# A change to a kernel

A Trainium2 kernel in Tile for eight cores. Each change is traced through the code before it is run; then its result is given, and at the end why.

## The inputs

From the reference program:

~~~python
D_MODEL = 1024
BATCH = 1
SEQ = 1024
DEPTH = 1
HEAD_DIM = 64
ROPE_THETA = 10000.0
EPS = 1e-6
ATTN_SCALE = HEAD_DIM ** -0.5
Q_BLOCK = 128
DSA_HEADS = 8
DSA_Q_RANK = 256
DSA_KV_RANK = 128
IDX_HEADS = 8
IDX_DIM = 64
IDX_SCALE = IDX_HEADS ** -0.5 * IDX_DIM ** -0.5
DSA_TOPK_MAX = 256
NSA_HEADS = 8
NSA_KV_HEADS = 2
NSA_GROUP = NSA_HEADS // NSA_KV_HEADS
CMP_BLOCK = 32
CMP_STRIDE = 16
SLC_BLOCK = 64
SLC_COUNT = 16
WINDOW = 512
FORCE_BONUS = 1e4
MIX_WIDTH = DSA_HEADS * HEAD_DIM + NSA_HEADS * HEAD_DIM
IN_SIZES = (DSA_Q_RANK, DSA_KV_RANK, IDX_DIM, IDX_HEADS,
            NSA_HEADS * HEAD_DIM, 3 * 2 * NSA_KV_HEADS * HEAD_DIM, NSA_HEADS * 3)
IN_WIDTH = sum(IN_SIZES)
MEM_LEN = 256
XATTN_HEADS = 4
XATTN_HEAD_DIM = 128
D_FF = 4 * D_MODEL
kernel_name = "hybrid_dsa_nsa_memory_block"
~~~

The reference program's inputs, by name, type and shape, before any split over the cores:

~~~text
x: bfloat16 [1, 1024, 1024]
mem: bfloat16 [1, 256, 1024]
norm1_g: bfloat16 [1, 1024]
w_in: bfloat16 [1, 1024, 1760]
dsa_cq_g: bfloat16 [1, 256]
dsa_ckv_g: bfloat16 [1, 128]
w_dsa_uq: bfloat16 [1, 256, 512]
w_dsa_ukv: bfloat16 [1, 128, 128]
w_idx_q: bfloat16 [1, 256, 512]
idx_k_ln_g: bfloat16 [1, 64]
idx_k_ln_b: bfloat16 [1, 64]
dsa_qn_g: bfloat16 [1, 64]
dsa_kn_g: bfloat16 [1, 64]
nsa_cmp_pe: bfloat16 [1, 2, 32, 64]
w_nsa_cmp: bfloat16 [1, 2, 32, 64, 64]
nsa_qn_g: bfloat16 [1, 64]
nsa_kn_g: bfloat16 [1, 3, 64]
w_out: bfloat16 [1, 1024, 1024]
norm2_g: bfloat16 [1, 1024]
mem_norm_g: bfloat16 [1, 1024]
w_xq: bfloat16 [1, 1024, 512]
w_xk: bfloat16 [1, 1024, 512]
w_xv: bfloat16 [1, 1024, 512]
xq_norm_g: bfloat16 [1, 128]
xk_norm_g: bfloat16 [1, 128]
w_xo: bfloat16 [1, 512, 1024]
norm3_g: bfloat16 [1, 1024]
w_ff_in: bfloat16 [1, 1024, 4096]
w_ff_out: bfloat16 [1, 4096, 1024]
~~~

## The kernel

This version passes the check below. Parts that the changes do not touch are left out, as marked.

~~~python
import numpy as np
import concourse.bass as bass
import concourse.tile as tile
from concourse import mybir
F32 = mybir.dt.float32
F16 = mybir.dt.float16
BF16 = mybir.dt.bfloat16
ALU = mybir.AluOpType
ACT = mybir.ActivationFunctionType
AX = mybir.AxisListType
NEG = -1.0e30
EPS = 1e-6
NITER = 12
NWARM = 8
ALLC = [list(range(8))]
def input_shard_spec():
    return {
        "mem": (None, "hbm", None),
        "w_xk": (None, None, ("core_a", "core_b")),
        "w_xv": (None, None, ("core_a", "core_b")),
    }
def _bf16(a):
    import ml_dtypes
    return np.ascontiguousarray(a, dtype=np.float32).astype(ml_dtypes.bfloat16)
def _tables():
    inv = (10000.0 ** (-np.arange(32) / 32)).astype(np.float32)
    def cs(pos):
        ang = pos.astype(np.float32)[:, None] * inv[None]
        c, s = np.cos(ang), np.sin(ang)
        return np.concatenate([c, c, -s, s], -1).astype(np.float32)
    i = np.arange(128)
    rope = np.stack([cs(8 * i + c) for c in range(8)])
# ... lines 33 to 59 left out
    sharedf = np.concatenate([np.eye(128, dtype=np.float32), ropec, np.broadcast_to(255.0 - np.arange(9, dtype=np.float32), (128, 9))], -1)
    return rope, _bf16(core), _bf16(shared), sharedf
def kernel(tc, ins, outs):
    nc = tc.nc
# ... lines 64 to 70 left out
    V, S, G, T, Y = nc.vector, nc.scalar, nc.gpsimd, nc.tensor, nc.sync
# ... lines 72 to 75 left out
    with tc.sbuf_pool(name="pp", bufs=1) as pp, tc.psum_pool(name="ps", bufs=1) as ps:
        cnt = [0]
        def P(shape, dt, name, pool=pp, tag=None, bufs=1):
            cnt[0] += 1
            return pool.tile(shape, dt, name=f"{name}_{cnt[0]}", tag=tag or f"{name}_{cnt[0]}", bufs=bufs)
        def PS(n, dt=F32, tag="a", bufs=2):
            cnt[0] += 1
            return ps.tile([128, n], dt, name=f"ps{tag}_{cnt[0]}", tag=f"ps{tag}", bufs=bufs)
        def row_bc(dst, ap1d, n, eng):
            eng.dma_start(out=dst, in_=ap1d.rearrange("(o n) -> o n", o=1).broadcast_to([128, n]))
# ... lines 86 to 99 left out
        MKV = P([128, 8, 256], F16, "MKV")
        xg = P([128, 2, 128], BF16, "xg")
        epsc = P([128, 1], F32, "epsc")
        V.memset(epsc[:], EPS)
        def rstd_of(ss, n, dim, pool, name, parts=128, newton=False):
            r = P([128, n], F32, name + "r", pool)
            if not newton:
                S.activation(r[0:parts], ss, ACT.Ln, scale=1.0 / dim, bias=epsc[0:parts])
                S.activation(r[0:parts], r[0:parts], ACT.Exp, scale=-0.5)
                return r
            a = P([128, n], F32, name + "a", pool)
            V.tensor_scalar(a[:], ss, 1.0 / dim, EPS, op0=ALU.mult, op1=ALU.add)
            l = P([128, n], F32, name + "l", pool)
            S.activation(l[:], a[:], ACT.Ln)
            S.activation(r[:], l[:], ACT.Exp, scale=-0.5)
            y2 = P([128, n], F32, name + "y2", pool)
            V.tensor_tensor(y2[:], r[:], r[:], op=ALU.mult)
            V.tensor_tensor(y2[:], y2[:], a[:], op=ALU.mult)
            V.tensor_scalar(y2[:], y2[:], -0.5, 1.5, op0=ALU.mult, op1=ALU.add)
            V.tensor_tensor(r[:], r[:], y2[:], op=ALU.mult)
            return r
        pb_cm = tc.sbuf_pool(name="pb", bufs=1)
        pb = pb_cm.__enter__()
# ... lines 123 to 130 left out
        S.dma_start(out=idb[:], in_=shared_d[:, 2048:2176])
        def w_in_load(a, b):
            Y.dma_start(out=w_in[:, :, a:b], in_=w["w_in"][:, a:b].rearrange("(k p) n -> p k n", p=128))
# ... lines 134 to 145 left out
        def gld(slot, ap1d, n=64):
            row_bc(hg[:, slot:slot + n // 64, :].rearrange("p a b -> p (a b)"), ap1d, n, G)
# ... lines 148 to 197 left out
        def x_tr(i, row, hf):
            xtp[i, hf] = PS(512, BF16, "a")
            for k in range(4):
                kk = 4 * hf + k
                T.transpose(xtp[i, hf][:, k * 128:(k + 1) * 128], row[:, kk * 128:(kk + 1) * 128], idb[:])
            S.copy(xT[i][:, 4 * hf:4 * hf + 4, :].rearrange("p a b -> p (a b)"), xtp[i, hf][:])
        for hf in range(2):
            V.tensor_tensor(xhr[:, halves[hf]], x_sb[:, halves[hf]], g1[:, halves[hf]], op=ALU.mult)
# ... lines 206 to 213 left out
        pj = [PS(512, F32, "p", 4) for _ in range(4)]
        def proj_mm(ci, hls=(0, 1), ks=range(8)):
            a, b = chunks[ci]
            for hl in hls:
                for k in ks:
                    T.matmul(pj[ci][:, 0:b - a], xT[hl][:, k, :], w_in[:, k, a:b], start=(k == 0 and hl == 0), stop=(k == 7 and hl == 1))
        def proj_evac(ci, act):
            a, b = chunks[ci]
            if act:
                S.activation(proj[:, a:b], pj[ci][:, 0:b - a], ACT.Copy, scale=rs1[:, 0:1])
            else:
                V.tensor_scalar(proj[:, a:b], pj[ci][:, 0:b - a], rs1[:, 0:1], None, op0=ALU.mult)
        kvn = proj[:, 968:1736].rearrange("p (b k g d) -> p b k g d", b=3, k=2, g=2)
        def rope_apply(dst, src, n, eng, table, parts=128):
            c2 = table[0:parts, 0:64].unsqueeze(1).broadcast_to([parts, n, 64])
            en = "g" if eng is G else "v"
            t1 = P([128, n, 64], F32, "rp1", ap, tag=f"rp1{en}_{n}")
            t2 = P([128, n, 64], F32, "rp2", ap, tag=f"rp2{en}_{n}")
            eng.tensor_tensor(t1[0:parts], src, c2, op=ALU.mult)
            for half in range(2):
                s = table[0:parts, 64 + 32 * half:96 + 32 * half].unsqueeze(1).broadcast_to([parts, n, 32])
                eng.tensor_tensor(t2[0:parts, :, 32 * half:32 * half + 32], src[:, :, 32 - 32 * half:64 - 32 * half], s, op=ALU.mult)
            eng.tensor_tensor(dst, t1[0:parts], t2[0:parts], op=ALU.add)
        khl = P([128, 9, 2, 64], F16, "khl", ap)
        ktl = P([128, 10, 128], F16, "ktl", ap)
        KI = P([128, 8, 128], F16, "KI", ap)
        KR = P([128, 8, 5, 128], F16, "KR", ap)
        VG = P([128, 8, 5, 65], F16, "VG", pb)
        CP = P([128, 8, 256], F32, "CP", tag="wxB")
        KB = P([128, 5, 8, 8, 16], F16, "KB", pb)
        KBv = KB[:].rearrange("p s k r q -> p s (k r q)")
        KIv = P([128, 8, 8, 16], F16, "KIv", pb, tag="KIv")
        cgm = tc.collective(replica_groups=ALLC, shared_outs=[KI[:], KR[:], CP[0:63], VG[:]], sems=4)
# ... lines 247 to 268 left out
        proj_mm(0, (1,))
        proj_evac(0, False)
        S.activation(j2[:], proj[:, 0:256], ACT.Square, accum_out=st[:, 0:1])
        S.activation(j3[:], proj[:, 256:384], ACT.Square, accum_out=st[:, 1:2])
# ... lines 273 to 295 left out
        ccl = P([128, 3, 128], F16, "ccl", ap)
        S.copy(cch[:].rearrange("p a b -> p (a b)"), ccp[:, 0:384])
        V.tensor_tensor(ccl[:].rearrange("p a b -> p (a b)"), ccp[:, 0:384], cch[:].rearrange("p a b -> p (a b)"), op=ALU.subtract)
        G.tensor_copy(khl[:, 6:8, 0, :], kvn[:, 0, 0])
# ... lines 300 to 321 left out
        def q_proj(j):
            qp = PS(512, F32, "p", 4)
            n_ = 0
            for t in (cch, ccl):
                for k in range(2):
                    T.matmul(qp[:], t[:, k, :], w_uq[:, k, j * 512:(j + 1) * 512], start=(n_ == 0), stop=(n_ == 3))
                    n_ += 1
            return qp[:].rearrange("p (h d) -> p h d", h=8)
        def q_hilo(j, src, eng, hicopy):
            rope_apply(qr_[j], src, 8, eng, rope)
            hicopy(qh_[j][0], qr_[j].unsqueeze(2).broadcast_to([128, 8, 2, 64]))
            eng.tensor_tensor(qh_[j][1], qr_[j], qh_[j][0][:, :, 0], op=ALU.subtract)
        def q_tr(j, evs, tag="p", nb=4):
            pair = []
            for hl in range(2):
                tp = PS(1024, F16, tag, nb)
                n_ = 64 if hl else 128
                for h in range(8):
                    T.transpose(tp[0:n_, h * 128:(h + 1) * 128], qh_[j][1][:, h] if hl else qh_[j][0][:, h].rearrange("p a b -> p (a b)"), id16[:])
                dst = P([128, 8, 8, 16], F16, f"qT{j}{hl}", pb, tag=f"qT{j}{hl}")
                evs[hl](dst[0:n_], tp[0:n_].rearrange("p (h b q) -> p b h q", h=8, b=8))
                pair.append(dst[:].rearrange("p b h q -> p b (h q)"))
            qT[j] = pair
        qi_ps = q_proj(0)
        kvp = PS(512, F32, "p", 4)
        T.matmul(kvp[:, 0:128], cch[:, 2, :], w_ukv[:], start=True, stop=False)
        T.matmul(kvp[:, 0:128], ccl[:, 2, :], w_ukv[:], start=False, stop=True)
        kir = P([128, 1, 64], F32, "kir", ap, tag="kir")
        rope_apply(kir[:], ki[:], 1, G, rope)
# ... lines 351 to 358 left out
        for s_ in range(2):
            T.transpose(ktp2[:, s_ * 128:(s_ + 1) * 128], khl[:, 6 + s_].rearrange("p a b -> p (a b)"), id16[:])
            T.transpose(ktp2[0:64, (2 + s_) * 128:(3 + s_) * 128], khl[:, 8, s_], id16[:])
        S.copy(ktl[:, 6:8].rearrange("p a b -> p (a b)"), ktp2[:, 0:256])
        S.copy(ktl[0:64, 8:10].rearrange("p a b -> p (a b)"), ktp2[0:64, 256:512])
        proj_mm(3, (0,))
        rope_apply(qr_[0], qi_ps, 8, V, rope)
# ... lines 366 to 370 left out
        T.transpose(ktp0[:, 0:128], khl[:, 5].rearrange("p a b -> p (a b)"), id16[:])
        S.copy(ktl[:, 5], ktp0[:, 0:128])
        i0 = cg_.remote_dma_broadcast_einops(KI[:], ktl[:, 5, :], remote_sem=s0, repeat="R p f -> S p R f")
        cg_.wait_inc(s0, i0, acquire=[KI[:]])
# ... lines 375 to 387 left out
        T.transpose(pep[0:64, 0:8], pe_r[:], idb[0:8, 0:8])
        S.copy(peT[:], pep[0:64, 0:8])
        S.copy(kvs[:], kvp[:, 0:128])
        kx = kvn[:, 1:3, 0]
        kss = P([128, 5], F32, "kss", ap)
        kh4 = kh[:, 0:4].rearrange("p (a b) d -> p a b d", a=2)
        S.activation(khs[:, 0:4].rearrange("p (a b) d -> p a b d", a=2), kx, ACT.Square)
        S.activation(khs[:, 4], kvs[:, 0:64], ACT.Square)
        q_tr(0, [S.copy, V.tensor_copy], "a", 2)
        cst = PS(512, F32, "p", 4)
        for kv in range(2):
            for j in range(4):
                T.matmul(cst[0:1, kv * 64:(kv + 1) * 64], peT[:, kv * 4 + j:kv * 4 + j + 1], wcmp[0:64, kv, j, :], start=(j == 0), stop=(j == 3))
        csb = P([1, 2, 2, 64], F32, "csb", ap)
        S.copy(csb[:], cst[0:1, 0:128].rearrange("p (k d) -> p k d", k=2).unsqueeze(2).broadcast_to([1, 2, 2, 64]))
        G.tensor_tensor(selw[:], rept, wq[:].unsqueeze(2).broadcast_to([128, 8, 128]), op=ALU.mult)
        V.tensor_reduce(kss[:], khs, axis=AX.X, op=ALU.add)
# ... lines 405 to 410 left out
        def ix_qk(b):
            nk = 128 * (b + 1)
            sp = PS(1024, F32, "a")
            rl = P([128, 1024], F32, "rl", pb, tag="rl", bufs=2)
            for c0 in range(0, nk, 512):
                c1 = min(nk, c0 + 512)
                T.matmul(sp[:, c0:c1], qT[0][0][:, b, :], KIf[:, c0:c1], start=True, stop=False)
                T.matmul(sp[:, c0:c1], qT[0][1][0:64, b, :], KIf[0:64, c0:c1], start=False, stop=True)
            S.activation(rl[:, 0:nk], sp[:, 0:nk], ACT.Relu)
            rls[b] = rl
        def ix_sum(b):
            nk = 128 * (b + 1)
            for c0 in range(0, nk, 512):
                c1 = min(nk, c0 + 512)
                T.matmul(scp[c0 // 512][:, 0:c1 - c0], selw[:, b, :], rls[b][:, c0:c1], start=(b == 7), stop=(b == c0 // 128), skip_group_check=True)
        scp = [PS(512, F32, "p", 4) for _ in range(2)]
        ix_qk(7)
        ix_qk(6)
        cp = PS(512, F32, "p", 4)
        T.matmul(cp[0:63, 0:256], ones1[:, 0:63], csb[:].rearrange("p a b c -> p (a b c)"), start=True, stop=False, skip_group_check=True)
        for kv in range(2):
            for g in range(2):
                for j in range(4):
                    o_ = cp[0:63, kv * 128 + g * 64:kv * 128 + g * 64 + 64]
                    if kv == 0:
                        T.matmul(o_, ktl[:, 6 + g, j:j + 125:2], wcmp[:, 0, j, :], start=False, stop=(j == 3), skip_group_check=True)
                    else:
                        T.matmul(o_, ktl[0:64, 8 + g, j:j + 125:2], wcmp[0:64, 1, j, :], start=False, stop=(j == 3), skip_group_check=True)
        ix_sum(7)
        cpm = P([128, 256], F32, "cpm", ap, tag="cpm")
        S.copy(cpm[0:63], cp[0:63, 0:256])
        G.tensor_copy(vrow[:, 0:2, 0:64], kvn[:, 1, 1])
        G.tensor_copy(vrow[:, 2:4, 0:64], kvn[:, 2, 1])
        G.tensor_copy(vrow[:, 4, 0:64], kvs[:, 64:128])
        i2 = cg_.remote_dma_broadcast_einops(VG[:].rearrange("p k a b -> p k (a b)"), vrow[:].rearrange("p a b -> p (a b)"), remote_sem=s2, repeat="R (kb ii) f -> S (R ii) kb f", sizes=dict(ii=16))
        cg_.wait_inc(s2, i2, acquire=[VG[:]])
        i3 = cg_.remote_dma_broadcast_einops(CP[0:63], cpm[0:63], remote_sem=s3, repeat="R p f -> S p R f")
# ... lines 448 to 458 left out
        def lob(kind, b):
            return max(0, b - 4) if kind == "win" else 0
        negms = {k: P([128, 8], F16, f"negm_{k}", pb) for k in ("slc", "win", "dsa", "cmp")}
        KS = {"slc": [0, 1], "win": [2, 3], "dsa": [4]}
        ix_qk(5)
# ... lines 464 to 468 left out
        for s_ in range(5):
            T.transpose(ktp[:, s_ * 128:(s_ + 1) * 128], khl[:, s_].rearrange("p a b -> p (a b)"), id16[:])
        S.copy(ktl[:, 0:5].rearrange("p a b -> p (a b)"), ktp[:, 0:640])
        i1 = cg_.remote_dma_broadcast_einops(KR[:].rearrange("p r a b -> p r (a b)"), ktl[:, 0:5, :].rearrange("p a b -> p (a b)"), remote_sem=s1, repeat="R p f -> S p R f")
        cg_.wait_inc(s1, i1, acquire=[KR[:]])
# ... lines 474 to 484 left out
        V.tensor_scalar(ge[:], proj[:, 1736:1760], -1.0, 80.0, op0=ALU.mult, op1=ALU.min)
        S.activation(ge[:], ge[:], ACT.Exp)
        V.tensor_scalar(ge[:], ge[:], 1.0, None, op0=ALU.add)
        V.reciprocal(gw[:], ge[:])
# ... lines 489 to 492 left out
        ix_qk(1)
        q_tr(2, [S.copy, S.copy])
        ix_sum(2)
        ix_qk(0)
# ... lines 497 to 505 left out
        qd_ps = q_proj(1)
        S.copy(qraw1[:], qd_ps)
        S.activation(qsq1[:], qraw1[:], ACT.Square)
        gp = PS(256, F32, "p", 4)
        for b in range(8):
            T.matmul(gp[:, b * 24:(b + 1) * 24], rep[:, b, :], gw16[:], start=True, stop=True)
        gps = P([128, 8, 24], F32, "gps", pb)
        S.copy(gps[:].rearrange("p a b -> p (a b)"), gp[:, 0:192])
        for s_ in range(2, 5):
            G.tensor_copy(KB[:, s_], KR[:, :, s_, :].rearrange("p r (k q) -> p k r q", k=8))
# ... lines 516 to 521 left out
        w1_cm = tc.sbuf_pool(name="w1p", bufs=1, side="right", reuse_waits="tile")
        w1p = w1_cm.__enter__()
# ... lines 524 to 530 left out
        KL = [KL4[0:65, i] for i in range(4)] + [KL1[:]]
        Y.dma_start(out=KL4[0:64, 0:2], in_=KBv[0:64, 0:2])
        Y.dma_start(out=KL4[0:64, 2:4], in_=KBv[0:64, 2:4])
        Y.dma_start(out=KL1[0:64], in_=KBv[0:64, 4])
        wxq = P([128, 8, 512], BF16, "wxq", pp, tag="wxA")
        wod = P([128, 4, 1024], BF16, "wod", ap)
# ... lines 537 to 568 left out
        def search(it, fill=None):
            half = 2.0 ** -(it + 1)
            cn = cns[:, it:it + 1]
            sg = P([128, 1], F32, "sg", pb, tag="sg")
            V.tensor_scalar(junk, s16[:], mid[:, 0:1], 0.0, op0=ALU.is_ge, op1=ALU.add, accum_out=cn)
            if fill:
                fill()
            V.tensor_scalar(sg[:], cn, 255.5, 0.5, op0=ALU.is_ge, op1=ALU.subtract)
            V.scalar_tensor_tensor(mid[:], sg[:], 2.0 * half, mid[:], op0=ALU.mult, op1=ALU.add)
        def max_pass(kind, b):
            q = qT[1] if kind == "dsa" else qT[2]
            ks = KS[kind]
            gw_ = 128 // len(ks)
            l0 = 128 * lob(kind, b)
            nk = 128 * (b + 1) - l0
            sp = PS(1024, F32, "a")
            for c0 in range(0, nk, 512):
                c1 = min(nk, c0 + 512)
                st_ = True
                if kind == "dsa":
                    T.matmul(sp[:, c0:c1], rep[:, b, :], mb[:].rearrange("p a b -> p (a b)")[:, l0 + c0:l0 + c1], start=True, stop=False, skip_group_check=True)
                    st_ = False
                elif kind == "win" and b >= 4 and c0 == 0:
                    T.matmul(sp[:, 0:128], idb[:], wm, start=True, stop=False, skip_group_check=True)
                    st_ = False
                if kind != "dsa" and c1 == nk:
                    T.matmul(sp[:, nk - 128:nk], idb[:], dm, start=st_, stop=False, skip_group_check=True)
                    st_ = False
                for gi, kslot in enumerate(ks):
                    T.matmul(sp[gw_ * gi:gw_ * (gi + 1), c0:c1], q[0][:, b, gw_ * gi:gw_ * (gi + 1)], KBv[:, kslot, l0 + c0:l0 + c1], start=st_, stop=True, skip_group_check=True)
            return lambda: V.tensor_reduce(negms[kind][:, b:b + 1], sp[:, 0:nk], axis=AX.X, op=ALU.max, negate=True)
        def row_pass(kind, bs):
            q = qT[1] if kind == "dsa" else qT[2]
            c0 = 128 * (bs[0] % 4)
            n = 128 * len(bs)
            mr = PS(512, F32, "p", 4) if kind == "cmp" else mrow_ps
            for j, b in enumerate(bs):
                T.matmul(mr[64:65, c0 + 128 * j:c0 + 128 * j + 128], negms[kind][:, b:b + 1], id16[:], start=True, stop=True, skip_group_check=True)
            S.copy(q[1][64:65, bs[0]:bs[0] + len(bs), :].rearrange("p b n -> p (b n)"), mr[64:65, c0:c0 + n])
        def keep_warm(n_):
            for _ in range(n_):
                T.matmul(mrow_ps[96:97, :], onesb[:, 0:1], fmm[:, 0:512], start=True, stop=True, skip_group_check=True)
        def st_tiles(kind, bp):
            bs = (2 * bp, 2 * bp + 1)
            pairs, singles = [], []
            for kb in range(lob(kind, bs[0]), bs[1] + 1):
                v = [b for b in bs if lob(kind, b) <= kb <= b]
                (pairs if len(v) == 2 else singles).append((kb, v))
            tiles, cur, n = [], [], 0
            for kb, v in pairs + singles:
                if n + len(v) > 4:
                    tiles.append(cur)
                    cur, n = [], 0
                cur.append((kb, v, n))
                n += len(v)
            tiles.append(cur)
            return tiles
        def st_pass(kind, tile_):
            dsa = kind == "dsa"
            q = qT[1] if dsa else qT[2]
            ks = KS[kind]
            gw_ = 128 // len(ks)
            tp = PS(512, F32, "p", 4)
            tpv = tp[:].rearrange("p (s n) -> p s n", s=4)
            pt = P([128, 4, 128], F16, "pt", ap, tag="pt", bufs=10)
            for kb, v, s0_ in tile_:
                nv = len(v)
                st_ = s0_ == 0
                if dsa:
                    T.matmul(tpv[:, s0_:s0_ + nv, :], mb[:, kb, :], rep[:, v[0]:v[0] + nv, :], start=st_, stop=False, skip_group_check=True)
                    st_ = False
                for hl in range(2):
                    for gi, kslot in enumerate(ks):
                        kst = KL[kslot][:, 128 * kb:128 * kb + 128] if hl else KBv[:, kslot, 128 * kb:128 * kb + 128]
                        T.matmul(tpv[:, s0_:s0_ + nv, gw_ * gi:gw_ * (gi + 1)], kst, q[hl][0:65 if hl else 128, v[0]:v[0] + nv, gw_ * gi:gw_ * (gi + 1)],
                                 start=st_, stop=(hl == 1 and gi == len(ks) - 1), skip_group_check=True)
                        st_ = False
                for jv, b in enumerate(v):
                    if not dsa and kb == b:
                        T.matmul(tpv[:, s0_ + jv, :], dm, idb[:], start=False, stop=True, skip_group_check=True)
                    elif kind == "win" and kb == b - 4:
                        T.matmul(tpv[:, s0_ + jv, :], wm, idb[:], start=False, stop=True, skip_group_check=True)
                    PTs[kind, b, kb] = (pt, s0_ + jv)
            n = tile_[-1][2] + len(tile_[-1][1])
            S.activation(pt[:, 0:n, :].rearrange("p b n -> p (b n)"), tp[:, 0:n * 128], ACT.Exp)
        def pv_pass(kind, b):
            ks = KS[kind]
            gw_ = 128 // len(ks)
            l0 = lob(kind, b)
            if (kind, b // 4) not in pvp:
                pvp[kind, b // 4] = PS(512, F32, "p", 4)
            pv = pvp[kind, b // 4]
            for gi in range(len(ks)):
                o_ = pv[gw_ * gi:gw_ * (gi + 1), (b % 4) * 65:(b % 4) * 65 + 65]
                for k in range(l0, b + 1):
                    pt, sl = PTs[kind, b, k]
                    T.matmul(o_, pt[:, sl, gw_ * gi:gw_ * (gi + 1)], VG[:, k, ks[gi], :], start=(k == l0), stop=(k == b))
            if b % 4 == 0 and kind != "dsa":
                pv_keep(kind, b // 4, pv)
        def pv_keep(kind, hb, pv):
            if kind not in pvs:
                pvs[kind] = P([128, 8, 65], F32, f"pvs_{kind}", pb)
            S.copy(pvs[kind][:, hb * 4:hb * 4 + 4, :].rearrange("p b c -> p (b c)"), pv[:, 0:260])
        def mem_kv():
            mkp = PS(512, F32, "p", 4)
            for k in range(8):
                T.matmul(mkp[:, 0:256], mT[:, k, :], wxkv[:, k, :], start=(k == 0), stop=(k == 7))
            S.activation(mkj[:], mkp[:, 0:128], ACT.Square, accum_out=mks[:])
            S.copy(mkv[:, 128:256], mkp[:, 128:256])
            rmk = rstd_of(mks[:], 1, 128, ap, "rmk")
            return lambda: V.scalar_tensor_tensor(mkn2[:], mkp[:, 0:128], rmk[:, 0:1], xgm[:], op0=ALU.mult, op1=ALU.mult)
        def mem_send():
            mkt = PS(1024, F16, "p", 4)
            T.transpose(mkt[:, 0:128], mkn2[:], id16[:])
            S.copy(mkv[:, 0:128], mkt[:, 0:128])
            with tc.collective(replica_groups=ALLC, shared_outs=[MKV[:]], sems=1) as cm_:
                (s4,) = cm_.sems
                i4 = cm_.remote_dma_broadcast_einops(MKV[:], mkv[:], remote_sem=s4, repeat="R p f -> S p R f")
                cm_.wait_inc(s4, i4, acquire=[MKV[:]])
        mkv = P([128, 256], F16, "mkv", ap)
        mks = P([128, 1], F32, "mks", ap)
        mkj = P([128, 128], F32, "mkj", ap)
        xgm = P([128, 128], F32, "xgm", ap)
        G.tensor_tensor(xgm[:], xg[:, 0, :], xg[:, 1, :], op=ALU.mult)
        G.tensor_scalar(xgm[:], xgm[:], float(128 ** -0.5), None, op0=ALU.mult)
        mkn2 = P([128, 128], F16, "mkn2", ap)
        sct = P([128, 1024], F32, "sct", pb, tag="rl", bufs=2)
        def pool_a():
            G.tensor_tensor(CP[0:63, 0:4], CP[0:63, 0:4], CP[0:63, 4:8], op=ALU.add)
            G.tensor_tensor(CP[0:63, 0:2], CP[0:63, 0:2], CP[0:63, 2:4], op=ALU.add)
            G.tensor_tensor(CP[0:63, 0], CP[0:63, 0], CP[0:63, 1], op=ALU.add)
            G.tensor_copy(vc[0:63, :, 0:64], CP[0:63, 0, 128:256].rearrange("p (g d) -> p g d", g=2))
        def pool_a2():
            for g in range(2):
                S.activation(kcs[0:63, g], kcr[:, g], ACT.Square, accum_out=kc2[0:63, g:g + 1])
            rkc = rstd_of(kc2[0:63], 2, 64, ap, "rkc", parts=63)
            G.tensor_tensor(kcn[0:63], kcr, rkc[0:63].unsqueeze(2).broadcast_to([63, 2, 64]), op=ALU.mult)
            G.tensor_tensor(kcn[0:63], kcn[0:63], hg[0:63, 0:1, :].broadcast_to([63, 2, 64]), op=ALU.mult)
            rope_apply(kcq[0:63], kcn[0:63], 2, G, ropec, parts=63)
            G.tensor_copy(kch[0:63, :, 0, :], kcq[0:63])
            G.tensor_tensor(kch[0:63, :, 1, :], kcq[0:63], kch[0:63, :, 0, :], op=ALU.subtract)
        qh1 = P([128, 2048], F16, "qh1", pb, tag="selw")
        qh_[1] = (qh1[:, 0:1024].rearrange("p (h b d) -> p h b d", h=8, b=2), qh1[:, 1024:1536].rearrange("p (h d) -> p h d", h=8))
        qr_[1] = P([128, 8, 64], F32, "qr1", pb, tag="KIv")[:]
        def pool_b():
            rq1 = rstd_of(qss[:, 0], 8, 64, pb, "rq1")
            G.tensor_tensor(qraw1[:], qraw1[:], rq1[:].unsqueeze(2).broadcast_to([128, 8, 64]), op=ALU.mult)
            G.tensor_tensor(qraw1[:], qraw1[:], hgs[:, 0:1, :].broadcast_to([128, 8, 64]), op=ALU.mult)
            rope_apply(qr_[1], qraw1[:], 8, G, rope)
            G.tensor_copy(qh_[1][0], qr_[1].unsqueeze(2).broadcast_to([128, 8, 2, 64]))
            G.tensor_tensor(qh_[1][1], qr_[1], qh_[1][0][:, :, 0], op=ALU.subtract)
        def pool_c():
            G.tensor_scalar(sct[:], tpos[:].rearrange("p a b c -> p (a b c)"), psc[:, 0:1], None, op0=ALU.mult)
            G.tensor_tensor(sct[:], sct[:], sc[:], op=ALU.add)
        def cmp_t():
            kcp = PS(1024, F16, "a")
            for g in range(2):
                T.transpose(kcp[:, g * 64:g * 64 + 63], kch[0:63, g].rearrange("p a b -> p (a b)"), id16[0:63, 0:63])
                S.copy(kcT[:, g, :], kcp[:, g * 64:g * 64 + 63])
                S.copy(kcL[0:64, g, :], kcp[0:64, g * 64:g * 64 + 63])
        def cmp_max():
            cs_ = PS(512, F32, "p", 4)
            csv = cs_[:, 0:504].rearrange("p (b n) -> p b n", b=8)
            T.matmul(cs_[:, 0:504], idb[:], core[:, 256:760], start=True, stop=False, skip_group_check=True)
            for b in range(8):
                for g in range(2):
                    T.matmul(csv[64 * g:64 * g + 64, b, :], qn[0][:, b, 64 * g:64 * g + 64], kcT[:, g, :], start=False, stop=True, skip_group_check=True)
            def red():
                cm32 = P([128, 8], F32, "cm32", ap)
                V.tensor_reduce(cm32[:], csv, axis=AX.X, op=ALU.max, negate=True)
                V.tensor_scalar(negms["cmp"][:], cm32[:], 60000.0, None, op0=ALU.min)
            return red
        def cmp_dg():
            row_pass("cmp", (0, 1, 2, 3))
            row_pass("cmp", (4, 5, 6, 7))
        PTc = P([128, 8, 128], F16, "PTc", pb, tag="qT01")
        def cmp_st():
            ctp = PS(1024, F32, "a")
            for b in range(8):
                o_ = ctp[0:63, b * 128:(b + 1) * 128]
                T.matmul(o_, core[:, 256 + 63 * b:256 + 63 * b + 63], idb[:], start=(b % 4 == 0), stop=False, skip_group_check=True)
            cv = ctp[0:63, :].rearrange("p (b n) -> p b n", b=8)
            for b0 in (0, 4):
                for g in range(2):
                    for hl in range(2):
                        T.matmul(cv[:, b0:b0 + 4, 64 * g:64 * g + 64], kcL[:, g, :] if hl else kcT[:, g, :], qn[hl][0:65 if hl else 128, b0:b0 + 4, 64 * g:64 * g + 64], start=False, stop=(hl == 1 and g == 1), skip_group_check=True)
            S.activation(PTc[0:63].rearrange("p a b -> p (a b)"), ctp[0:63, :], ACT.Exp)
        def cmp_pv():
            for hb in range(2):
                pv = PS(512, F32, "p", 4)
                for b in range(4 * hb, 4 * hb + 4):
                    for g in range(2):
                        T.matmul(pv[64 * g:64 * g + 64, (b % 4) * 65:(b % 4) * 65 + 65], PTc[0:63, b, 64 * g:64 * g + 64], vc[0:63, g, :], start=True, stop=True)
                pv_keep("cmp", hb, pv)
        y9 = P([128, 9], F32, "y9", pb)
        V.memset(y9[:], NEG)
# ... lines 765 to 771 left out
        def fin0():
            V.tensor_scalar(hi[:], mid[:], half, None, op0=ALU.add)
            V.scalar_tensor_tensor(chs[:], cns[:], 255.5, cns[:], op0=ALU.is_lt, op1=ALU.mult)
            V.tensor_scalar(los[:], mid[:], -half - 2.0 ** -10, 1.001, op0=ALU.add, op1=ALU.mult)
            V.tensor_scalar(junk, s16[:], hi[:, 0:1], -60000.0, op0=ALU.is_ge, op1=ALU.mult)
            V.tensor_reduce(ch[:], chs[:], axis=AX.X, op=ALU.max)
            V.tensor_tensor(los[:], los[:], amax[:], op=ALU.mult)
        def fin1():
            V.scalar_tensor_tensor(y[:], junk, 1.0e25, sct[:], op0=ALU.mult, op1=ALU.add)
            V.tensor_scalar(ch[:], ch[:], 247.0, None, op0=ALU.max)
        def fin2():
            V.max(y9[:, 0:8], y[:])
            V.tensor_scalar(y9[:], y9[:], los[:, 0:1], None, op0=ALU.max)
            V.scalar_tensor_tensor(y9[:], ix9, ch[:, 0:1], y9[:], op0=ALU.is_equal, op1=ALU.mult)
            V.tensor_reduce(thr[:], y9[:], axis=AX.X, op=ALU.add)
            V.tensor_scalar(junk, sct[:], thr[:, 0:1], NEG, op0=ALU.is_lt, op1=ALU.mult)
        On = P([128, 8, 64], F16, "On", pb)
        Od = P([128, 8, 64], F16, "Od", pb)
        oTn = P([128, 4, 8, 16], F16, "oTn", ap)
        oTd = P([128, 4, 8, 16], F16, "oTd", ap)
        id2 = id16[:].rearrange("p (k t i) -> p t k i", k=4, t=2)
        def o_tr(O, oT, b0, b1, cp):
            op_ = PS(512, F32, "p", 4)
            for b in range(b0, b1):
                for par in range(2):
                    T.matmul(op_[64 * par:64 * par + 64, (b - b0) * 64:(b - b0 + 1) * 64], O[:, b, :], id2[:, par], start=True, stop=True, skip_group_check=True)
            cp(oT[:, :, b0:b1, :], op_[:, 0:64 * (b1 - b0)].rearrange("p (b k i) -> p k b i", b=b1 - b0, k=4))
        def o_proj(oT, wo, last, nhs=(0, 1)):
            for nh in nhs:
                for k in range(4):
                    T.matmul(xpa[nh][:], oT[:, k].rearrange("p b i -> p (b i)"), wo[:, k, nh * 512:(nh + 1) * 512], start=False, stop=(last and k == 3), skip_group_check=True)
        def dsa_fin(hb):
            rec = P([128, 8], F32, "rec", ap, tag="rec", bufs=3)
            pvv = pvp["dsa", hb][:, 0:260].rearrange("p (b c) -> p b c", b=4)
            rs_ = slice(hb * 4, hb * 4 + 4)
            V.tensor_scalar(rec[:, rs_], pvv[:, :, 64], 1e-30, None, op0=ALU.max)
            V.reciprocal(rec[:, rs_], rec[:, rs_])
            V.tensor_tensor(Od[:, rs_, :], pvv[:, :, 0:64], rec[:, rs_].unsqueeze(2).broadcast_to([128, 4, 64]), op=ALU.mult)
        on = P([128, 8, 64], F32, "on", pb)
        gate = P([128, 8, 3], F32, "gate", pb)
        gsel = P([128, 8, 3, 8], F32, "gsel", ap)
        def gates():
            for b3 in range(3):
                G.tensor_tensor(gsel[:, :, b3, :], gps[:, :, b3:24:3], hm.unsqueeze(1).broadcast_to([128, 8, 8]), op=ALU.mult)
        def nsa_fin(br, kind):
            rec = P([128, 8], F32, "rec", ap, tag="rec", bufs=3)
            V.tensor_scalar(rec[:], pvs[kind][:, :, 64], 1e-30, None, op0=ALU.max)
            V.reciprocal(rec[:], rec[:])
            V.tensor_tensor(rec[:], rec[:], gate[:, :, br], op=ALU.mult)
            rb = rec[:].unsqueeze(2).broadcast_to([128, 8, 64])
            if br == 0:
                G.tensor_tensor(on[:], pvs[kind][:, :, 0:64], rb, op=ALU.mult)
            else:
                ont = P([128, 8, 64], F32, "ont", ap, tag="ont")
                G.tensor_tensor(ont[:], pvs[kind][:, :, 0:64], rb, op=ALU.mult)
                G.tensor_tensor(on[:] if br == 1 else On[:], on[:], ont[:], op=ALU.add)
        S.copy(mT[:].rearrange("p a b -> p (a b)"), mp[:])
        pool_a()
        dve = [lambda f, it=it: search(it, f) for it in range(NITER)]
        for f_ in (fin0, fin1, fin2):
            dve.append(lambda f, f_=f_: (f_(), f and f()))
        def tick(f=None, n_=1):
            for _ in range(n_):
                if dve:
                    dve.pop(0)(f)
                    f = None
            if f:
                f()
        def stream(pairs, hook, hook2):
            n_ = len(pairs)
            for i in range(n_ + 2):
                A = pairs[i] if i < n_ else None
                B = pairs[i - 1] if 1 <= i <= n_ else None
                C = pairs[i - 2] if i >= 2 else None
                bt = [] if B is None else ["cmp"] if B[0] == "cmp" else [(B[0], t) for t in st_tiles(*B)]
                def st_next():
                    if bt:
                        t = bt.pop(0)
                        cmp_st() if t == "cmp" else st_pass(*t)
                hook(i)
                if A and A[0] == "cmp":
                    cmp_t()
                    tick(cmp_max())
                elif A:
                    tick(max_pass(A[0], 2 * A[1] + 1), 2 if i in (1, 2) else 1)
                if B:
                    if B[0] == "cmp":
                        cmp_dg()
                    else:
                        row_pass(B[0], (2 * B[1], 2 * B[1] + 1))
                if i == 0:
                    tick(max_pass(A[0], 2 * A[1]))
                    keep_warm(8)
                if i in (3, 4, 5):
                    keep_warm(2)
                if C and C[0] == "cmp":
                    cmp_pv()
                elif C:
                    pv_pass(C[0], 2 * C[1] + 1)
                st_next()
                st_next()
                if A and A[0] != "cmp" and i:
                    tick(max_pass(A[0], 2 * A[1]), 2 if i in (1, 2) else 1)
                if i in (3, 4, 5):
                    keep_warm(2)
                while bt:
                    st_next()
                if C and C[0] != "cmp":
                    pv_pass(C[0], 2 * C[1])
                hook2(i)
        xpa = None
        def hook(i):
            if i == 1:
                pool_a2()
                V.tensor_reduce(qss[:, 0], qsq1[:], axis=AX.X, op=ALU.add)
                gates()
                pool_c()
            if i == 2:
                pool_b()
                dve.insert(2, lambda f, g_=mem_kv(): (f and f(), g_()))
            if i == 4:
                V.tensor_reduce(gate[:], gsel[:], axis=AX.X, op=ALU.add)
                mem_send()
            if i == 6:
                q_tr(1, [S.copy, S.copy])
            if i == 9:
                assert not dve
                nsa_fin(0, "cmp")
            if i == 10:
                nsa_fin(1, "slc")
            if i == 11:
                nsa_fin(2, "win")
        def hook2(i):
            nonlocal xpa
            if i == 12:
                dsa_fin(1)
                xpa = [PS(512, F32, "a") for _ in range(2)]
                for nh in range(2):
                    T.matmul(xpa[nh][:], idb[:], x_sb[:, nh * 512:(nh + 1) * 512], start=True, stop=False, skip_group_check=True)
                o_tr(On, oTn, 0, 8, S.copy)
            if i == 13:
                o_tr(Od, oTd, 4, 8, S.copy)
                o_proj(oTn, won, False, (0,))
        stream([("slc", 3), ("slc", 2), ("slc", 1), ("slc", 0), ("cmp", 0), ("win", 3), ("win", 2), ("win", 1), ("win", 0),
                ("dsa", 3), ("dsa", 2), ("dsa", 1), ("dsa", 0)], hook, hook2)
        dsa_fin(0)
        o_proj(oTn, won, False, (1,))
        o_tr(Od, oTd, 0, 4, V.tensor_copy)
        o_proj(oTd, wod, True)
        W1.append(P([128, 4096], BF16, "W17", w1p, tag="W17"))
        Y.dma_start(out=W1[7][:], in_=w["w_ff_in"][896:1024, :])
        wxo = P([128, 4, 1024], BF16, "wxo", pp, tag="wxB")
        Y.dma_start(out=wxo[:], in_=w["w_xo"].rearrange("(k p) n -> p k n", p=128))
        pc_cm.__exit__(None, None, None)
        pb_cm.__exit__(None, None, None)
        with tc.sbuf_pool(name="mp", bufs=1, reuse_waits="tile") as mp_:
            W2 = P([128, 32, 1024], BF16, "W2", mp_)
            for k in range(4):
                Y.dma_start(out=W2[:, k * 8:(k + 1) * 8, :], in_=w["w_ff_out"][k * 1024:(k + 1) * 1024, :].rearrange("(a p) n -> p a n", p=128))
            def gain_T(src, gslot, name):
                hrow = P([128, 1024], F16, name + "h", mp_, tag="nh")
                hT = P([128, 8, 128], F16, name + "T", mp_)
                for nh in range(2):
                    V.tensor_tensor(hrow[:, nh * 512:(nh + 1) * 512], src[nh][:], gB[:, gslot, nh * 512:(nh + 1) * 512], op=ALU.mult)
                    tp = PS(512, F16, "p", 4)
                    for k in range(4):
                        kk_ = nh * 4 + k
                        T.transpose(tp[:, k * 128:(k + 1) * 128], hrow[:, kk_ * 128:(kk_ + 1) * 128], id16[:])
                    S.copy(hT[:, nh * 4:nh * 4 + 4, :].rearrange("p a b -> p (a b)"), tp[:])
                return hT
            def sumsq(src, name):
                j = P([128, 1024], BF16, name + "j", mp_, tag="nj")
                s_ = P([128, 2], F32, name + "s", mp_)
                for nh in range(2):
                    S.activation(j[:, nh * 512:(nh + 1) * 512], src[nh][:], ACT.Square, accum_out=s_[:, nh:nh + 1])
                return s_
            h2T = gain_T(xpa, 0, "h2")
            qps = PS(512, F32, "p", 4)
            for kh in range(2):
                for h in range(4):
                    for k in range(4 * kh, 4 * kh + 4):
                        T.matmul(qps[:, h * 128:(h + 1) * 128], wxq[:, k, h * 128:(h + 1) * 128], h2T[:, k, :], start=(k == 0 and h == 0), stop=(k == 7 and h == 3), skip_group_check=True)
            for nh in range(2):
                V.tensor_copy(x1[:, nh * 512:(nh + 1) * 512], xpa[nh][:])
            s2 = sumsq(xpa, "h2")
            qxT = P([128, 4, 128], F16, "qxT", mp_)
            S.copy(qxT[:].rearrange("p a b -> p (a b)"), qps[:])
            qsq_ = P([128, 4, 128], BF16, "qsq", mp_)
            V.tensor_tensor(s2[:, 0:1], s2[:, 0:1], s2[:, 1:2], op=ALU.add)
# ... lines 961 to 970 left out
            S.activation(rqx[:], qsp[:, 0:4], ACT.Ln, scale=1.0 / 128, bias=s2[:, 0:1])
            S.activation(rqx[:], rqx[:], ACT.Exp, scale=-0.5)
            nmx = P([128, 4], F32, "nmx", mp_)
            px = P([128, 4, 256], F16, "px", mp_)
# ... lines 975 to 977 left out
            for hp in range(2):
# ... lines 979 to 981 left out
                for h in (2 * hp, 2 * hp + 1):
                    S.activation(px[:, h, :], sx[hp][:, (h % 2) * 256:(h % 2 + 1) * 256], ACT.Exp, bias=nmx[:, h:h + 1], scale=rqx[:, h:h + 1], accum_out=sm[:, h:h + 1])
            xpb = [PS(512, F32, "a") for _ in range(2)]
            for nh in range(2):
                T.matmul(xpb[nh][:], idf, x1[:, nh * 512:(nh + 1) * 512], start=True, stop=False, skip_group_check=True)
            for hp in range(2):
                hs = slice(2 * hp, 2 * hp + 2)
# ... lines 989 to 996 left out
            for hp in range(2):
                hs = slice(2 * hp, 2 * hp + 2)
                oxp = PS(512, F32, "p", 4)
                for h in range(2):
                    for a in range(2):
                        T.matmul(oxp[:, h * 128:(h + 1) * 128], MKr[:, 2 * hp + h, a, 128:256], pxT[:, 4 * hp + 2 * h + a, :], start=(a == 0), stop=(a == 1))
                S.copy(oxT[:, hs, :].rearrange("p a b -> p (a b)"), oxp[:, 0:256])
            for nh in range(2):
                for h in range(4):
                    T.matmul(xpb[nh][:], oxT[:, h, :], wxo[:, h, nh * 512:(nh + 1) * 512], start=False, stop=(h == 3), skip_group_check=True)
            h3T = gain_T(xpb, 1, "h3")
            x2 = P([128, 1024], F32, "x2", mp_)
# ... lines 1009 to 1026 left out
            outv = out[0].rearrange("(i r) d -> i r d", r=8)
            for ci, (a, b) in enumerate(((0, 256), (256, 512), (512, 768), (768, 1024))):
                oall = P([128, 8, b - a], BF16, "oall", tag=("wxA", "wxB")[ci]) if ci < 2 else P([128, 8, b - a], BF16, "oall", mp_)
                yp = PS(512, F32, "p", 4)
                for f in range(32):
# ... lines 1032 to 1041 left out
~~~

## The check

Each version is built for the chip and then run in the instruction-level simulator with its race detector on. The run must end, and the outputs must be finite and agree with the reference within bounds. A version can fail by a data race, a semaphore race, a deadlock, NaN or inf, wrong values, a read of memory that it has not written, or a refusal by the build. The simulator fills memory that was never written with NaN and refuses most reads of bytes that still belong to an earlier tile. Tile gives a tile its slot at its first write; tiles of one tag take their slots in the order in which the code first writes them, while other ready work may be reordered; a deadlock over slots is found when the kernel is built.

## Change 1, to the kernel above

~~~diff
--- before.py
+++ after.py
@@ -637,20 +637,25 @@
                 if dsa:
                     T.matmul(tpv[:, s0_:s0_ + nv, :], mb[:, kb, :], rep[:, v[0]:v[0] + nv, :], start=st_, stop=False, skip_group_check=True)
                     st_ = False
-                for hl in range(2):
-                    for gi, kslot in enumerate(ks):
-                        kst = KL[kslot][:, 128 * kb:128 * kb + 128] if hl else KBv[:, kslot, 128 * kb:128 * kb + 128]
-                        T.matmul(tpv[:, s0_:s0_ + nv, gw_ * gi:gw_ * (gi + 1)], kst, q[hl][0:65 if hl else 128, v[0]:v[0] + nv, gw_ * gi:gw_ * (gi + 1)],
-                                 start=st_, stop=(hl == 1 and gi == len(ks) - 1), skip_group_check=True)
-                        st_ = False
+                for gi, kslot in enumerate(ks):
+                    T.matmul(tpv[:, s0_:s0_ + nv, gw_ * gi:gw_ * (gi + 1)], KBv[:, kslot, 128 * kb:128 * kb + 128], q[0][:, v[0]:v[0] + nv, gw_ * gi:gw_ * (gi + 1)],
+                             start=st_, stop=False, skip_group_check=True)
+                    st_ = False
                 for jv, b in enumerate(v):
                     if not dsa and kb == b:
                         T.matmul(tpv[:, s0_ + jv, :], dm, idb[:], start=False, stop=True, skip_group_check=True)
                     elif kind == "win" and kb == b - 4:
                         T.matmul(tpv[:, s0_ + jv, :], wm, idb[:], start=False, stop=True, skip_group_check=True)
                     PTs[kind, b, kb] = (pt, s0_ + jv)
-            n = tile_[-1][2] + len(tile_[-1][1])
-            S.activation(pt[:, 0:n, :].rearrange("p b n -> p (b n)"), tp[:, 0:n * 128], ACT.Exp)
+            def finish():
+                for kb, v, s0_ in tile_:
+                    nv = len(v)
+                    for gi, kslot in enumerate(ks):
+                        T.matmul(tpv[:, s0_:s0_ + nv, gw_ * gi:gw_ * (gi + 1)], KL[kslot][:, 128 * kb:128 * kb + 128], q[1][0:65, v[0]:v[0] + nv, gw_ * gi:gw_ * (gi + 1)],
+                                 start=False, stop=True, skip_group_check=True)
+                n = tile_[-1][2] + len(tile_[-1][1])
+                S.activation(pt[:, 0:n, :].rearrange("p b n -> p (b n)"), tp[:, 0:n * 128], ACT.Exp)
+            return finish
         def pv_pass(kind, b):
             ks = KS[kind]
             gw_ = 128 // len(ks)
@@ -675,8 +680,9 @@
                 T.matmul(mkp[:, 0:256], mT[:, k, :], wxkv[:, k, :], start=(k == 0), stop=(k == 7))
             S.activation(mkj[:], mkp[:, 0:128], ACT.Square, accum_out=mks[:])
             S.copy(mkv[:, 128:256], mkp[:, 128:256])
+            S.copy(mkk[:], mkp[:, 0:128])
             rmk = rstd_of(mks[:], 1, 128, ap, "rmk")
-            return lambda: V.scalar_tensor_tensor(mkn2[:], mkp[:, 0:128], rmk[:, 0:1], xgm[:], op0=ALU.mult, op1=ALU.mult)
+            return lambda: V.scalar_tensor_tensor(mkn2[:], mkk[:], rmk[:, 0:1], xgm[:], op0=ALU.mult, op1=ALU.mult)
         def mem_send():
             mkt = PS(1024, F16, "p", 4)
             T.transpose(mkt[:, 0:128], mkn2[:], id16[:])
@@ -688,6 +694,7 @@
         mkv = P([128, 256], F16, "mkv", ap)
         mks = P([128, 1], F32, "mks", ap)
         mkj = P([128, 128], F32, "mkj", ap)
+        mkk = P([128, 128], F32, "mkk", ap)
         xgm = P([128, 128], F32, "xgm", ap)
         G.tensor_tensor(xgm[:], xg[:, 0, :], xg[:, 1, :], op=ALU.mult)
         G.tensor_scalar(xgm[:], xgm[:], float(128 ** -0.5), None, op0=ALU.mult)
@@ -844,10 +851,13 @@
                 B = pairs[i - 1] if 1 <= i <= n_ else None
                 C = pairs[i - 2] if i >= 2 else None
                 bt = [] if B is None else ["cmp"] if B[0] == "cmp" else [(B[0], t) for t in st_tiles(*B)]
-                def st_next():
-                    if bt:
+                def st_two():
+                    fs = []
+                    while bt and len(fs) < 2:
                         t = bt.pop(0)
-                        cmp_st() if t == "cmp" else st_pass(*t)
+                        fs.append(cmp_st if t == "cmp" else st_pass(*t))
+                    for f in fs:
+                        f()
                 hook(i)
                 if A and A[0] == "cmp":
                     cmp_t()
@@ -862,20 +872,15 @@
                 if i == 0:
                     tick(max_pass(A[0], 2 * A[1]))
                     keep_warm(8)
-                if i in (3, 4, 5):
-                    keep_warm(2)
                 if C and C[0] == "cmp":
                     cmp_pv()
                 elif C:
                     pv_pass(C[0], 2 * C[1] + 1)
-                st_next()
-                st_next()
+                st_two()
                 if A and A[0] != "cmp" and i:
                     tick(max_pass(A[0], 2 * A[1]), 2 if i in (1, 2) else 1)
-                if i in (3, 4, 5):
-                    keep_warm(2)
                 while bt:
-                    st_next()
+                    st_two()
                 if C and C[0] != "cmp":
                     pv_pass(C[0], 2 * C[1])
                 hook2(i)
~~~

### Trace

1. The diff, hunk by hunk.
 - `st_pass`: the hi matmuls (`KBv` × `q[0]`) and the mask matmuls run at the call. The lo matmuls (`KL` × `q[1][0:65]`) and the `ACT.Exp` move into a returned `finish`. Touches `tp` (tag psp, 4 slots), `pt` (tag pt, 10 slots), start/stop flags.
 - `mem_kv`: adds `S.copy(mkk[:], mkp[:, 0:128])`; the returned lambda reads `mkk` instead of `mkp`.
 - new `mkk`, [128,128] F32 in pool `ap`, 512 bytes per partition.
 - `stream`: `st_next` becomes `st_two`, which opens up to two tiles and then finishes both; four `keep_warm(2)` calls per trip of i = 3, 4, 5 shrink to none.

2. Python scoping. Does `finish` of the first tile see the second tile's names? Each `st_pass` call has its own `tp`, `tpv`, `pt`, `q`, `ks`, `gw_`, `tile_`, and `finish` binds `kb, v, s0_, nv, n` locally. For the string "cmp", `fs.append(cmp_st if t == "cmp" else st_pass(*t))` stores the function, and `f()` calls it. `st_next` has no remaining caller. `mkk` is assigned before `stream` runs, hence before `hook(2)` evaluates `mem_kv()`.

3. Accumulation bits in `tp`. For slc, bs = (6,7): kb 0..6 are pairs and kb 7 is a single, 15 entries, so tiles hold 4, 4, 4, 3. In the first, kb=0 has s0_=0: the gi=0 hi matmul has start=True and clears the whole bank on the written quadrants; gi=1 has start=False and overwrites fresh columns. kb=1 at s0_=2 has start=False and also overwrites. Then `finish` adds lo onto set bits at the same columns. Could the second tile's start=True clear the first's bits in between? The PSUM page of the Trainium skill limits that clear to the bank holding the output; a psp tile of 512 fp32 fills one bank, and two live tiles occupy different slots. For dsa, start sits on the `mb` matmul and every later one is False, as it must be. The mask now comes before lo; that reorders an fp32 sum at masked places, where the exponential vanishes, while diagonal-visible places have the mask's zero. The stop flag now goes True for gi=0 as well; the same page says it has no effect on the chip, and every one of these matmuls has `skip_group_check=True`.

4. Operands of the lo part. `q[1]` row 64 comes from `S.copy(q[1][64:65, ...])` in `row_pass(B[0], ...)`, which the code issues before `st_two()`. Moving the read later cannot put it before that write. `KL[kslot]` rows and shapes are the former ones: 65 rows against `q[1][0:65]`. The `ACT.Exp` reads `tp[:, 0:n*128]`; in the last slc tile n = 2+1 = 3, and all 384 columns were written by hi.

5. How many psp slots are wanted at once? The two-open scheme has a hard requirement: the second tile's first matmul precedes the first tile's Exp, so the second needs a slot not held by the first. PSUM has 8 banks. Tag psa has 2 slots sized for 1024 F32, which is 4 banks; psp has 4 banks. No bank is left for another tag, so `mrow_ps`, whose allocation is not printed, must sit in psa or psp. At i = 12 `xpa` takes both psa slots for good, and `row_pass` still writes `mrow_ps` at i = 13; so it holds one psp slot throughout the stream. Three remain.

6. Trip by trip, counting what is still held once all earlier code has finished.
 - i=1: B = slc 3, C none. mrow, tp1, tp2: 3.
 - i=2: `hook` makes `mkp`; C = slc 3 opens `pvp["slc",1]`; B = slc 2 (11 entries, 3 tiles). If `mkp` were held: mrow, mkp, pv, tp1, tp2 = 5. Is it? The readers of `mkp` are now Square, the copy to `mkv` and the copy to `mkk`, all on ScalarE and all issued ahead of these tiles. So it is released without any later work, and the count is 4.
 - i=3: C = slc 2 continues the same pv; B = slc 1 has 7 entries, 2 tiles; 4 held. At b = 4 `pv_keep` copies it out.
 - i=4: `mem_send` takes `mkt`, released by its copy. `tick(cmp_max())` runs `red`, or the search and then `red`, before the rest, which frees `cs_`. pv for hb 0, one slc 0 tile: mrow, pv, tp = 3.

7. The later trips.
 - i=5: pv(slc,0) and mrow are held; two `mr` tiles from `cmp_dg` are each freed by the ScalarE copy. `cmp_st` uses psa, in the same place among the psa writes as formerly.
 - i=6: `q_tr(1)` takes two, freed by copies; `cmp_pv` takes two, freed by `pv_keep`; then win 3 (10 entries, 3 tiles) opens two with mrow: 3.
 - i=7 and 8: pv(win,1), mrow, two tiles: 4.
 - i=10: C = win 0, pv(win,0); B = dsa 3 with 15 entries: mrow, pv, two tiles, 4.
 - i=12: pv(dsa,1) is held until `dsa_fin(1)` in `hook2`; dsa 1 has 7 entries, 2 tiles: 4. `o_tr` comes after both finishes and `dsa_fin(1)`.
 - i=13: dsa 0 has one tile; pv(dsa,0), mrow: 3, then `op_`.
 Two pv tiles are never open together. Four is the peak, exactly the slot count, and each finish depends only on work issued ahead of it, so nothing circular arises.

8. Tag pt. Its first write is the Exp, in `finish` order f1, f2, which is the creation order. Live tiles are C's and B's: 4+3 at i=2, 3+4 at most elsewhere, against 10. `PTs` entries are recorded at opening but read by `pv_pass` only in the next trip, after both `finish` calls.

9. Engine order around the new copy. `mkk` is written by ScalarE from PSUM, which that engine may read, into SBUF F32. VectorE reads it in the lambda placed by `dve.insert(2, ...)`. At i=2 the ticks pop two entries, then two more, so the third entry runs within i=2; `mkn2` is ready for `mem_send` at i=4. Tile orders the ScalarE write before the VectorE read. Both tensor inputs of that instruction start at partition 0, which avoids the quadrant hazard the VectorE page warns of.

10. Removed `keep_warm`. It wrote `mrow_ps[96:97]`, which no printed line reads; `row_pass` writes row 64 itself before copying it. Nothing needs the result of the dropped matmuls. The warm-up at i=0 stays.

11. Space. `mkk` adds 512 bytes to `ap`. The total cannot be formed because tiles of that pool lie in omitted lines; the growth is small.

12. Weighing. The riskiest access is the second open `tp` at i=2, where a fifth psp holder would deadlock the build; `S.copy(mkk[:], mkp[:, 0:128])` closes it by freeing `mkp` early. What stays unproved is the slot of `mrow_ps` and the `ap` total; a further hidden psp holder would give a deadlock. The forecast is a pass.

Verdict before the run: it passes the check (chance of passing: 85 in 100).

### Result

The version passed the check.

## Why change 1 passed

A near version deadlocked:

~~~text
concourse.bass_interp.DeadlockException: Deadlock detected!
Tile psp_242_1011 (needed by I-1013, InstMatmult from kernel.py::641) is waiting for a slot of tag 'psp' of pool 'ps' (bufs=4); all of that tag's slots are held by psp_186_783, psp_234_958, psp_239_988, psp_240_1005.
Tile W17_346_1802 (needed by I-1803, InstDMACopy from kernel.py::925) is waiting for a slot of tag 'W17' of pool 'w1p' (bufs=1); all of that tag's slots are held by KL4_167_739.
Tile wxo_347_1804 (needed by I-1805, InstDMACopy from kernel.py::927) is waiting for a slot of tag 'wxB' of pool 'pp' (bufs=1); all of that tag's slots are held by won_171_751.
[cut]
~~~

From that version to this one:

~~~diff
--- before.py
+++ after.py
@@ -681,6 +681,7 @@
             S.activation(mkj[:], mkp[:, 0:128], ACT.Square, accum_out=mks[:])
             S.copy(mkv[:, 128:256], mkp[:, 128:256])
+            S.copy(mkk[:], mkp[:, 0:128])
             rmk = rstd_of(mks[:], 1, 128, ap, "rmk")
-            return lambda: V.scalar_tensor_tensor(mkn2[:], mkp[:, 0:128], rmk[:, 0:1], xgm[:], op0=ALU.mult, op1=ALU.mult)
+            return lambda: V.scalar_tensor_tensor(mkn2[:], mkk[:], rmk[:, 0:1], xgm[:], op0=ALU.mult, op1=ALU.mult)
         def mem_send():
             mkt = PS(1024, F16, "p", 4)
@@ -694,4 +695,5 @@
         mks = P([128, 1], F32, "mks", ap)
         mkj = P([128, 128], F32, "mkj", ap)
+        mkk = P([128, 128], F32, "mkk", ap)
         xgm = P([128, 128], F32, "xgm", ap)
         G.tensor_tensor(xgm[:], xg[:, 0, :], xg[:, 1, :], op=ALU.mult)
~~~

The tight place is trip i = 2 of `stream`. `st_two` makes `st_pass` run for two tiles before either `finish`, so two `tp` tiles of tag psp must hold slots together. The pv tile of `("slc", 3)`, opened by `pv_pass`, holds a third, and `mrow_ps` very likely a fourth, though its allocation is not printed. Tag psp has 4 slots.

`mkp` is allocated in the same trip, before those tiles. In this version its three readers are the Square, the copy to `mkv` and `S.copy(mkk[:], mkp[:, 0:128])`. All are ScalarE work that needs no later psp tile, so the slot comes back and the second `tp` gets it.

In the near version the deferred lambda still read `mkp[:, 0:128]` on VectorE. It is third in `dve`, so it runs at the tick after the first `st_two()`. `mkp` then stayed held while the second `tp` asked for a slot. On TensorE its first matmul comes before the lo matmuls that the first tile's Exp waits for. It also comes before the `max_pass` matmuls whose reduction the third `dve` entry runs ahead of its read of `mkp`. So nothing was released. The message fits: the tile needed by an `InstMatmult` waits with four psp holders. `cnt` numbers the tiles in code order, so `psp_240` and `psp_242` are the two `tp` (241 is the `pt` between them), `psp_239` is the pv tile and `psp_234` is `mkp`; `psp_186` is very likely `mrow_ps`. The `W17` and `wxo` waits are later tiles queued behind it. Tile's slot rule, from the message, decides the case.

On a chip. No chip run of this version is shown, and a pass in the simulator leaves that open.

The trace in hindsight. The forecast was right. Step 6 decided it: `mkp` freed by ScalarE readers, count 4 against 4 slots. Step 1's "four `keep_warm(2)` calls per trip of i = 3, 4, 5" is false: the diff removes two such calls per trip. Step 9's "the ticks pop two entries, then two more" agrees with `2 if i in (1, 2) else 1`. Step 8's "4+3 at i=2, 3+4 at most elsewhere" holds as a bound of 7 against 10, but the split is miswritten: at i = 11, C is dsa 3 with 4 tiles and B is dsa 2 with 3, so 4+3 occurs again. Step 6's "the search and then `red`" at i = 4 is inexact: `search` calls `fill()` after its counting pass and before its last two instructions, so `red` runs inside the search; `cs_` is still freed early. Step 5 inferred the unseen slot of `mrow_ps`; the pass does not name that tile, but it shows that the psp slots and the `ap` space suffice.

To carry over. When a change keeps two PSUM tiles of one tag open at once, count every holder of that tag in each trip, and count as held each earlier tile whose last reader is issued only after the second tile is opened and waits for work queued behind that tile's first matmul, deferred lambdas included.
